# A change to a kernel

A Trainium2 kernel in Tile. Each change is traced through the code before it is run; then its result is given, and at the end why.

## The inputs

From the reference program:

~~~python
D_MODEL = 1024
BATCH = 1
SEQ = 256
DEPTH = 2
CTX_LEN = 256
GRID_W = 64
FN_GROUPS = 4
FN_GROUP_DIM = 128
FN_WIDTH = FN_GROUPS * FN_GROUP_DIM
DA_HEADS = 4
DA_HEAD_DIM = 64
DA_V_DIM = 2 * DA_HEAD_DIM
DA_QK_WIDTH = DA_HEADS * 2 * DA_HEAD_DIM
DA_V_WIDTH = DA_HEADS * DA_V_DIM
DA_Q_BLOCK = 128
NA_HEADS = 8
NA_HEAD_DIM = 64
NA_WIDTH = NA_HEADS * NA_HEAD_DIM
NA_ROWS = 8
NA_COLS = 16
NA_Q_BLOCK_W = 16
NA_K_BLOCK_W = 32
ROPE_THETA = 10000.0
ROPE_AXIS_DIM = DA_HEAD_DIM // 2
N_BRANCH = 3
PROJ_SPLITS = (
    FN_WIDTH,
    FN_WIDTH + DA_QK_WIDTH,
    FN_WIDTH + 2 * DA_QK_WIDTH,
    FN_WIDTH + 2 * DA_QK_WIDTH + DA_V_WIDTH,
    FN_WIDTH + 2 * DA_QK_WIDTH + DA_V_WIDTH + NA_WIDTH,
    FN_WIDTH + 2 * DA_QK_WIDTH + DA_V_WIDTH + 2 * NA_WIDTH,
    FN_WIDTH + 2 * DA_QK_WIDTH + DA_V_WIDTH + 3 * NA_WIDTH,
)
PROJ_WIDTH = PROJ_SPLITS[-1] + N_BRANCH * D_MODEL
D_FF = 2816
CONV_W = 3
N_MOD = 6
NORM_EPS = 1e-6
SUBLN_EPS = 1e-5
NEG_INF = -1e30
def setup_inputs(seed=0):
    out = dict(first_inputs(seed))
    for name, value in second_inputs(seed + 1).items():
        if name != "x":
            out[name + "_2"] = value
    return out
def setup_inputs(seed=0):
    import zlib
    import numpy as np
    out = dict(_drawn_inputs(seed))
    spreads = {}
    factors = {'g_mix': 8.0,
     'g_ffn': 5.57,
     'b_gate': 8.0,
     'lam': 3.034,
     'subln_g': 8.0,
     'rpb': 8.0,
     'conv_b': 5.706,
     'ffn1_norm_2': 4.843,
     'mix_norm_2': 3.89,
     'ffn2_norm_2': 6.025,
     'kv_norm_2': 8.0,
     'nsa_k_norm_2': 8.0,
     'cmp_pos_k_2': 8.0,
     'cmp_pos_v_2': 24.592,
     'nsa_q_norm_2': 8.0}
    for name, (base, spread) in spreads.items():
        noise = np.random.default_rng([zlib.crc32(name.encode()), seed]).standard_normal(out[name].shape)
        drawn = base * np.exp(spread * noise) if base else spread * noise
        out[name] = __import__('jax').numpy.asarray(drawn.astype(out[name].dtype))
    for name, factor in factors.items():
        out[name] = (out[name] * factor).astype(out[name].dtype)
    return out
~~~

## The kernel

This version passes the check below. Parts that the changes do not touch are left out, as marked.

~~~python
import math
from contextlib import ExitStack, contextmanager
import numpy as np
import concourse.bass as bass
from concourse import mybir
F32 = mybir.dt.float32
R32 = mybir.dt.float32r
AF = mybir.ActivationFunctionType
ALU = mybir.AluOpType
AX = mybir.AxisListType
PSUM = bass.MemoryType.PSUM
D = 1024
NT = 256
DFF = 2816
NF = DFF // 128
KD = D // 128
NEG = -1e30
# ... lines 18 to 21 left out
def _consts():
    c = {}
    p = np.arange(128)
    ident = np.eye(128, dtype=np.float32)
    tri_sb = np.where(p[:, None] >= p[None, :], np.float32(NEG), np.float32(0))
    tri_at = np.where(p[None, :] > p[:, None], np.float32(NEG), np.float32(0))
# ... lines 28 to 36 stand in the diff
    b2 = np.concatenate([np.cos(b), -np.sin(b)], 1) / 16
    b2 = b2.reshape(2, 128, 512).transpose(1, 0, 2).reshape(128, 1024)
    c["k_dft"] = np.concatenate([cs, b2], 1).astype(np.float32)
    t = np.arange(NT)
    d = p % 64
    axis, half, f = d // 32, (d // 16) % 2, d % 16
    inv = np.float32(10000.0) ** (-np.arange(16, dtype=np.float32) / 16)
    pos = np.where(axis[:, None] == 0, (t // 64)[None, :], (t % 64)[None, :]).astype(np.float32)
    ang = pos * inv[f][:, None]
    sgn = np.where(half == 0, -1.0, 1.0).astype(np.float32)[:, None]
    inv2 = np.power(np.float32(500000.0), -np.arange(0, 16, 2, dtype=np.float32) / 16)
    rot = d < 16
    ang2 = t[None, :].astype(np.float32) * inv2[d % 8][:, None]
    sgn2 = np.where(d < 8, -1.0, 1.0).astype(np.float32)[:, None]
    cos2 = np.where(rot[:, None], np.cos(ang2), np.float32(1))
    sin2 = np.where(rot[:, None], np.sin(ang2) * sgn2, np.float32(0))
    c["k_rope"] = np.concatenate([np.cos(ang), np.sin(ang) * sgn], 1).astype(np.float32)
    c["k_rope2"] = np.concatenate([cos2, sin2], 1).astype(np.float32)
# ... lines 55 to 58 left out
    na = np.where(ok, np.float32(0), np.float32(NEG))
    ce = np.arange(16) * 16 + 31
    tt = p[:, None, None] + 128 * np.arange(2)[None, :, None]
    cm = np.where(((ce[None, None, :] <= tt) & (np.arange(16) < 15)[None, None, :]) | (tt < 31),
                  np.float32(0), np.float32(NEG)).reshape(128, 32)
    av = (tt[:, :, 0] >= 31).astype(np.float32)
    blkpos = (np.arange(128) % 15) * 16 + 31
    ang3 = blkpos[:, None].astype(np.float32) * inv2[None, :]
    c["k_small"] = np.concatenate([na, cm, av, np.cos(ang3), np.sin(ang3)], 1).astype(np.float32)
    return {n: np.ascontiguousarray(v, dtype=np.float32) for n, v in c.items()}
# ... lines 69 to 81 left out
def _pack_vec(I):
    vec = np.zeros((128, NV), np.float32)
    vec2 = np.zeros((128, NV2), np.float32)
    def put(n, a):
        o, w = VOFF[n]
        (vec2 if n in dict(_VEC2) else vec)[:, o:o + w] = a
    for n in ("b_ada", "g_mix", "g_ffn", "b_gate", "conv_w", "conv_b", "g_final", "ffn1_norm_2",
              "mix_norm_2", "ffn2_norm_2", "kv_norm_2", "subln_g", "c", "c_ctx"):
        put(n, I[n].reshape(-1, 128).T)
    put("qn", np.tile(I["nsa_q_norm_2"].reshape(64), 2)[:, None])
    put("kn", np.tile(I["nsa_k_norm_2"][1:], (1, 2)).T)
    put("pos_k", I["cmp_pos_k_2"].reshape(16, 128).T)
    put("pos_v", I["cmp_pos_v_2"].reshape(16, 128).T)
# ... lines 95 to 98 left out
    put("w2v", np.concatenate([w2v, w2v], 2).reshape(128, 256))
    return vec, vec2
def _pack_stream(I, order):
    out = np.zeros((NCH, CH, 128, 128), np.float32)
# ... lines 103 to 117 left out
def _arrays(I, order):
    A = dict(_consts())
    A["vec"], A["vec2"] = _pack_vec(I)
    x = np.stack([I["x"].reshape(NT, D), I["ctx"].reshape(NT, D)])
    A["xt"] = np.ascontiguousarray(x.reshape(2, NT, KD, 128).transpose(0, 3, 2, 1))
    A["wada"] = np.ascontiguousarray(
        I["w_ada"].reshape(2, KD, 128, 3, 2, 1024).transpose(0, 3, 1, 4, 2, 5)).reshape(96, 128, 1024)
    w1 = np.stack([I["cmp_k_w1_2"], I["cmp_v_w1_2"]]).reshape(2, 4, 4, 128, 256)
    A["cw1"] = np.ascontiguousarray(w1.transpose(0, 1, 3, 2, 4)).reshape(8, 128, 1024)
    r = I["rpb"][:, :, ::-1, ::-1].reshape(2, 8 * 465)
# ... lines 128 to 134 stand in the diff
class _Stop(Exception):
    pass
class Builder:
    def __init__(self, nc, tc, A, out, dbg=None):
        self.nc, self.tc, self.A, self.out, self.dbg = nc, tc, A, out, dbg
        self.order = []
# ... lines 141 to 148 left out
    def pool(self, name, bufs=1, space=None):
        stop = None
        kw = {} if space is None else dict(space=space)
        with self.tc.tile_pool(name=name, bufs=bufs, **kw) as p:
# ... lines 153 to 161 left out
    def ps(self, tag):
        return self.psp.tile([128, 512], F32, tag=tag, name="ps_" + tag, bufs=self.psb[tag])
    def wt(self):
# ... lines 165 to 167 left out
        if i % CH == 0:
            self.raw = self.rawp.tile([128, CH, 128], F32, tag="raw", name="raw")
            nc.sync.dma_start(self.raw, self.A["wst"][i // CH].rearrange("p (c n) -> p c n", n=128))
# ... lines 171 to 177 left out
    def mm3(self, out, sh, sl, mh, ml, start, stop):
        mm = self.nc.tensor.matmul
        mm(out, sh, mh, start=start, stop=False)
        mm(out, sh, ml, start=False, stop=False)
        mm(out, sl, mh, start=False, stop=stop)
    def fm(self, spec, xh, xl, cols, tag="mm"):
# ... lines 184 to 186 left out
        ps = self.ps(tag)
        n = cols.stop - cols.start
        for k in range(kn):
            h, l, s = self.wt()
            self.mm3(ps[:, :n], h[:, s], l[:, s], xh[:, k, cols], xl[:, k, cols], k == 0, k == kn - 1)
        return ps
    def tm(self, spec, xh, xl, ntb, tags=("mm", "mm", "s", "s")):
# ... lines 194 to 196 left out
        mm = self.nc.tensor.matmul
        for k in range(kn):
# ... lines 199 to 201 left out
            for t in range(ntb):
                ah, al = xh[:, k, t * 128:(t + 1) * 128], xl[:, k, t * 128:(t + 1) * 128]
                mm(pss[t], ah, wh, start=k == 0, stop=False)
                mm(pss[t], ah, wl, start=False, stop=False)
                mm(pss[t], al, wh, start=False, stop=k == kn - 1)
        return pss
    def split(self, src, h, l, eng=None):
        self.nc.scalar.copy(h, src)
        (eng or self.nc.vector).tensor_sub(l, src, h.bitcast(F32))
# ... lines 211 to 213 left out
    def rstd(self, acc, dim, eps, tag="t"):
        nc = self.nc
        n = acc.shape[-1] // 128
        ps = self.ps(tag)
# ... lines 218 to 221 left out
        nc.vector.tensor_scalar(m, ps[:, :n], 1.0 / dim, eps, op0=ALU.mult, op1=ALU.add)
        r = self.smp.tile([128, n], F32, tag="rs_r", name="rs_r", bufs=4)
        self.pow_half(r, m)
        return r
    def bcast(self, r, n, tag="t"):
        ps = self.ps(tag)
        for t in range(n):
            self.nc.tensor.matmul(ps[:, t * 128:(t + 1) * 128], r[:, t:t + 1].to_broadcast([128, 128]),
                                  self.ident, start=True, stop=True)
        return ps
    def acc_sq(self, acc, i, src, scale=1.0):
        nc = self.nc
        if i == 0:
            nc.scalar.activation(acc, src, AF.Square, scale=scale)
            return
        sq = self.smp.tile([128, NT], F32, tag="sq", name="sq", bufs=2)
        nc.scalar.activation(sq, src, AF.Square, scale=scale)
        eng = nc.gpsimd if i < 6 else nc.vector
        eng.tensor_add(acc, acc, sq)
    def newacc(self, tag):
        return self.smp.tile([128, NT], F32, tag="acc" + tag, name="acc", bufs=1)
# ... lines 243 to 256 left out
    def load_consts(self):
        nc, A = self.nc, self.A
# ... lines 259 to 262 left out
        self.ident, self.ones = [ksq[:, i * 128:(i + 1) * 128] for i in range(2)]
# ... lines 264 to 274 left out
    def gemv(self, l, g):
        nc = self.nc
        ps = self.ps("g")
        for k in range(KD):
            for hf in range(2):
                raw = self.rawp.tile([128, CH, 128], F32, tag="raw", name="raw")
                r2 = raw.rearrange("p c n -> p (c n)")
# ... lines 282 to 305 left out
        elif g == 1:
            gt = self.cst.tile([128, KD, 2], F32, name=f"gt{l}")
# ... lines 308 to 320 left out
            t = self.smp.tile([128, NT], F32, tag="sq", name="nm_t", bufs=2)
# ... lines 322 to 326 left out
    def first_block(self):
        nc, A = self.nc, self.A
# ... lines 329 to 391 left out
    def fourier(self, l, co, fah, fal):
        nc = self.nc
        ns = 2 if co else 1
        W = ns * NT
        with self.pool("fo") as fp:
            cf = fp.tile([128, 1280], F32, name="dft")
# ... lines 398 to 427 left out
        for t, ps in enumerate(pss):
            self.split(ps, vh[:, t], vl[:, t])
    def branch(self, l, b, wname, xh, xl, js, macc, co, mh=None, ml=None):
        nc = self.nc
        W = 512 if co else NT
        for j in js:
            pg = self.fm(("w_in", l, 0, KD, slice(3584 + b * 1024 + j * 128, 3584 + b * 1024 + (j + 1) * 128)),
                         self.ah, self.al, slice(0, W))
            T = self.smp.tile([128, W], F32, tag="br_t", name="br_t")
# ... lines 437 to 446 left out
    def mixer(self, l, co, accx, accc):
        nc = self.nc
        ns = 2 if co else 1
        W = ns * NT
# ... lines 451 to 487 left out
    def residual(self, ps, g, j, ns, accx, accc, post=None):
# ... lines 489 to 495 left out
    def att_tile(self, shape, dt, tag, bufs=1):
        return self.atp.tile(shape, dt, tag=tag, name=tag, bufs=bufs)
    def rope_mul(self, src, tab, mask, out, scale=None):
# ... lines 499 to 509 left out
    def da_head(self, l, co, h, vh, vl, dbh, dbl):
        nc = self.nc
        ns = 2 if co else 1
        W = ns * NT
        mask = [i ^ 16 for i in range(32)]
        qk = []
        for name, c0, w, sc in (("q", 512, W, 0.125), ("k", 1024, 512, None)):
            ps = self.fm(("w_in", l, 0, KD, slice(c0 + h * 128, c0 + (h + 1) * 128)), self.ah, self.al, slice(0, w))
            th = self.att_tile([128, 512], R32, name + "h", 2)
# ... lines 519 to 530 left out
        qh, ql, kh, kl = qk
        po = self.ps("o")
        for s in range(ns):
# ... lines 534 to 538 left out
            for t in range(2):
                qc = slice(s * NT + t * 128, s * NT + (t + 1) * 128)
                sm = self.att_tile([128, 8], F32, "da_sm", 2)
                P = []
                for m in range(2):
# ... lines 544 to 548 left out
                    nc.scalar.activation(p[:, :n], ps[:, :n], AF.Exp, bias=sm[:, m:m + 1],
                                         accum_out=sm[:, 2 + m:3 + m])
# ... lines 551 to 556 left out
                pt = self.ps("t")
# ... lines 558 to 567 left out
        sq = self.att_tile([128, 512], F32, "P", 3)
# ... lines 569 to 574 left out
    def na_pair(self, l, co, p, vh, vl, nch, ncl):
        nc = self.nc
        ns = 2 if co else 1
        W = ns * NT
        ps = self.fm(("w_in", l, 0, KD, slice(2048 + p * 128, 2048 + (p + 1) * 128)), self.ah, self.al, slice(0, W))
        qh = self.att_tile([128, 512], R32, "qh", 2)
        ql = self.att_tile([128, 512], R32, "ql", 2)
# ... lines 582 to 584 left out
        ps = self.fm(("w_in", l, 0, KD, slice(2560 + p * 128, 2560 + (p + 1) * 128)), self.ah, self.al, slice(0, 512))
        kh = self.att_tile([128, 512], R32, "kh", 2)
        kl = self.att_tile([128, 512], R32, "kl", 2)
        self.split(ps, kh, kl)
        for hh in range(2):
            h = 2 * p + hh
            rr = slice(64 * hh, 64 * hh + 64)
            bm = []
            rp = self.A["rpbf"]
            for qt in range(2):
# ... lines 595 to 602 left out
                nc.gpsimd.tensor_tensor(bm[qt].rearrange("p (a b) -> p a b", a=4),
                                        br[:, ::-1].rearrange("p (a b) -> p a b", a=4),
                                        self.small[:, None, 0:64].to_broadcast([128, 4, 64]), op=ALU.add)
            po = self.ps("o")
            for s in range(ns):
# ... lines 608 to 612 left out
                for t in range(2):
                    qc = slice(s * NT + t * 128, s * NT + (t + 1) * 128)
                    sm = self.att_tile([128, 8], F32, "da_sm", 2)
                    ps = self.ps("s")
                    self.mm3(ps[:, :n], qh[rr, qc], ql[rr, qc], kh[rr, k0:k0 + n], kl[rr, k0:k0 + n], True, True)
                    if s == 0:
                        nc.vector.tensor_add(ps[:, :NT], ps[:, :NT], bm[t])
                    nc.vector.tensor_reduce(sm[:, 0:1], ps[:, :n], axis=AX.X, op=ALU.max, negate=True)
                    P = self.att_tile([128, 512], F32, "P", 3)
                    nc.scalar.activation(P[:, :n], ps[:, :n], AF.Exp, bias=sm[:, 0:1], accum_out=sm[:, 1:2])
                    nc.vector.reciprocal(sm[:, 2:3], sm[:, 1:2])
                    nc.vector.tensor_scalar(P[:, :n], P[:, :n], sm[:, 2:3], None, op0=ALU.mult)
                    pt = self.ps("t")
                    for k in range(nk):
                        nc.tensor.transpose(pt[:, k * 128:(k + 1) * 128], P[:, k * 128:(k + 1) * 128], self.ident)
                    v = pt[:, :n].rearrange("p (k q) -> p k q", q=128)
                    self.split(v, wh[:, :nk, t * 128:(t + 1) * 128], wl[:, :nk, t * 128:(t + 1) * 128])
                for k in range(nk):
                    kt = k + k0 // 128
                    e = slice(p * 128, (p + 1) * 128)
                    self.mm3(po[:, s * NT:(s + 1) * NT], vh[:, kt, e], vl[:, kt, e], wh[:, k], wl[:, k],
                             k == 0, k == nk - 1)
            self.split(po[rr, :W], nch[rr, p, :W], ncl[rr, p, :W])
    def conv_ffn(self, l, co, accx, accc, post=None):
        nc = self.nc
        ns = 2 if co else 1
        W = ns * NT
        nh = NF // ns
        with self.pool("ff") as fp:
            for c in range(ns):
                gh = fp.tile([128, nh, W], R32, tag="gh", name="gh")
                gl = fp.tile([128, nh, W], R32, tag="gl", name="gl")
                for i in range(nh):
                    ab = []
                    for half in range(2):
                        f = half * NF + c * nh + i
                        ps = self.fm(("w_up", l, 0, KD, slice(f * 128, (f + 1) * 128)), self.ah, self.al, slice(0, W))
                        u = fp.tile([128, ns, NT], F32, tag="u" + "ab"[half], name="u", bufs=2)
                        pv = ps[:, :W].rearrange("p (s n) -> p s n", s=ns)
                        w = [self.vec("conv_w", (l * 3 + j) * 44 + f) for j in range(3)]
                        nc.scalar.activation(u, pv, AF.Identity, scale=w[1], bias=self.vec("conv_b", l * 44 + f))
                        nc.vector.scalar_tensor_tensor(u[:, :, 1:], pv[:, :, :-1], w[0], u[:, :, 1:],
                                                       op0=ALU.mult, op1=ALU.add)
                        nc.vector.scalar_tensor_tensor(u[:, :, :-1], pv[:, :, 1:], w[2], u[:, :, :-1],
                                                       op0=ALU.mult, op1=ALU.add)
# ... lines 658 to 660 left out
                    self.split(ab[0], gh[:, i], gl[:, i])
# ... lines 662 to 669 left out
    def prep(self, acc, targets):
        nc = self.nc
        def post(j):
            if acc is not None:
                self.acc_sq(acc, j, self.hx[:, j])
            for gcol, (oh, ol) in targets:
                g = gcol(j)
                nc.scalar.activation(oh[:, j], self.hx[:, j], AF.Identity, scale=g)
# ... lines 678 to 691 left out
        self.nc.scalar.copy(R, self.bcast(r, 2)[:, :NT])
        return R
    def gaincol(self, n, i=0):
        return lambda j: self.vec(n, i * 8 + j)
    def second_block(self, acc1, acc2):
        nc, A = self.nc, self.A
# ... lines 698 to 707 stand in the diff
                nc.tensor.matmul(ps[:, t:t + 1], acc2[:, t * 128:(t + 1) * 128], self.ones[:, 0:1],
                                 start=True, stop=True)
            m = self.smp.tile([128, 2], F32, tag="rs_m", name="rs_m")
            r12 = self.smp.tile([128, 2], F32, tag="rs_r", name="r12", bufs=4)
            nc.vector.tensor_mul(m, r1, r1)
            nc.vector.tensor_mul(m, m, ps[:, 0:2])
            nc.vector.tensor_scalar(m, m, 1.0 / D, 1e-6, op0=ALU.mult, op1=ALU.add)
# ... lines 715 to 738 left out
            self.rope2 = c2.tile([128, 2, NT], F32, name="rope2")
            nc.scalar.dma_start(self.rope2, A["k_rope2"].rearrange("p (c n) -> p c n", c=2))
# ... lines 741 to 751 left out
    def store(self, j):
        nc = self.nc
        ps = self.ps("t")
        for t in range(2):
            nc.tensor.transpose(ps[:, t * 128:(t + 1) * 128], self.hx[:, j, t * 128:(t + 1) * 128], self.ident)
        o = self.smp.tile([128, NT], F32, tag="sq", name="st", bufs=2)
# ... lines 758 to 760 left out
    def swiglu(self, name, l, O, R, post):
        nc = self.nc
        a = slice(0, NT)
        with self.pool("f2") as fp:
            gh = fp.tile([128, NF, NT], R32, name="g2h")
            gl = fp.tile([128, NF, NT], R32, name="g2l")
            for i in range(NF):
                u = []
                for half in range(2):
                    f = half * NF + i
                    ps = self.fm((name + "_w_in_2", l, 0, KD, slice(f * 128, (f + 1) * 128)), *O, a)
                    t = fp.tile([128, NT], F32, tag="u" + "ab"[half], name="u", bufs=2)
# ... lines 773 to 776 left out
                self.split(u[0], gh[:, i], gl[:, i])
            for j in range(KD):
                ps = self.fm((name + "_w_out_2", l, 0, NF, slice(j * 128, (j + 1) * 128)), gh, gl, a)
                nc.vector.scalar_tensor_tensor(self.hx[:, j], ps[:, a], 0.5, self.hx[:, j],
                                               op0=ALU.mult, op1=ALU.add)
# ... lines 782 to 787 left out
    def sb_mixer(self, O, r, R, post):
        nc = self.nc
        with self.pool("sb") as sp:
            T = lambda w, tag, dt=F32, bufs=2: sp.tile([128, w], dt, tag=tag, name=tag, bufs=bufs)
            vh = sp.tile([128, 2, D], R32, name="vh")
            vl = sp.tile([128, 2, D], R32, name="vl")
            oh = sp.tile([128, KD, NT], R32, name="oh")
            ol = sp.tile([128, KD, NT], R32, name="ol")
            for hf in range(2):
                c = slice(hf * 512, (hf + 1) * 512)
                pss = self.tm(("sb_w_qkv_2", 0, 0, KD, slice(2048 + hf * 512, 2048 + (hf + 1) * 512)), *O, 2)
                for t, ps in enumerate(pss):
                    ins = nc.scalar.activation(vh[:, t, c], ps, AF.Identity, scale=r[:, t:t + 1])
                    nc.vector.scalar_tensor_tensor(vl[:, t, c], ps, r[:, t:t + 1], vh[:, t, c].bitcast(F32),
# ... lines 802 to 808 stand in the diff
                                 *O, slice(0, NT))
                    f = T(NT, "f")
                    if i == 0:
                        nc.vector.scalar_tensor_tensor(f, ps[:, :NT], sc, R, op0=ALU.mult, op1=ALU.mult)
                    else:
                        nc.vector.tensor_mul(f, ps[:, :NT], R)
# ... lines 815 to 821 stand in the diff
                    z = self.ps("s")
                    self.mm3(z[:, 0:256], kh[rr, 0:128], kl[rr, 0:128], qh[rr], ql[rr], True, True)
                    self.mm3(z[:, 256:384], kh[rr, 128:256], kl[rr, 128:256], qh[rr, 128:256], ql[rr, 128:256],
                             True, True)
                    zm, a = T(384, "zm"), T(384, "a")
                    nc.vector.tensor_add(zm, z[:, :384], self.mask_sb)
                    nc.vector.scalar_tensor_tensor(a, zm, -1.0, zm, op0=ALU.mult, op1=ALU.max)
                    nc.scalar.activation(a, a, AF.Exp, scale=-1.0)
                    nc.scalar.activation(a, a, AF.Ln, bias=1.0)
                    nc.vector.scalar_tensor_tensor(a, zm, 0.0, a, op0=ALU.max, op1=ALU.add)
                    E = self.ps("tg"[hh])
                    nc.tensor.matmul(E[:, 0:256], self.suff, a[:, 0:256], start=True, stop=False)
                    nc.tensor.matmul(E[:, 128:256], self.ones, a[:, 256:384], start=False, stop=True)
                    nc.tensor.matmul(E[:, 256:384], self.suff, a[:, 256:384], start=True, stop=True)
                    nc.vector.tensor_sub(zm, zm, E[:, :384])
                    nc.scalar.activation(zm, zm, AF.Exp)
                    wh, wl = T(384, "wth", R32), T(384, "wtl", R32)
                    self.split(zm, wh, wl, nc.gpsimd)
                    e = slice(p * 128, (p + 1) * 128)
                    o = hh * 256
                    self.mm3(po[:, o:o + 256], vh[:, 0, e], vl[:, 0, e], wh[:, 0:256], wl[:, 0:256], True, False)
                    self.mm3(po[:, o + 128:o + 256], vh[:, 1, e], vl[:, 1, e], wh[:, 256:384], wl[:, 256:384],
                             False, True)
                for hh in range(2):
                    rr = slice(64 * hh, 64 * hh + 64)
                    self.split(po[rr, hh * 256:(hh + 1) * 256], oh[rr, p], ol[rr, p])
            self.out_proj("sb_w_out_2", oh, ol, post)
    def rope_part(self, src, out, T):
        nc = self.nc
        mask = [i ^ 8 if i < 16 else i for i in range(32)]
        sh, t1 = T(NT, "rp_s"), T(NT, "rp_1")
        nc.vector.stream_shuffle(sh, src, mask)
# ... lines 854 to 861 stand in the diff
        return ps
    def nsa_kv(self, O, r, R):
        nc = self.nc
        kp = self.kvp
        a = slice(0, NT)
        KKh = kp.tile([128, 4, 2, NT], R32, name="KKh")
        KKl = kp.tile([128, 4, 2, NT], R32, name="KKl")
# ... lines 869 to 876 stand in the diff
            T = lambda w, tag, dt=F32, bufs=2: tp.tile([128, w], dt, tag=tag, name=tag, bufs=bufs)
            v2 = T(448, "v2", bufs=1)
            nc.scalar.dma_start(v2, self.A["vec2"][:, 512:960])
            kn0, w2k, w2v = v2[:, 0:64], v2[:, 64:192], v2[:, 192:448]
            X2 = []
            for w in range(2):
                x2 = tp.tile([128, 5, NT], F32, name=f"x2{w}")
# ... lines 884 to 886 left out
                for q in range(2):
                    ps = unit(w * 256 + q * 128)
                    f = T(NT, "f")
# ... lines 890 to 892 left out
                        nc.scalar.copy(x2[0:64, 2 * q + hf], s)
                        nc.vector.tensor_copy(x2[64:128, 2 * q + hf, 0:255], s[:, 1:256])
            for b, i in ((0, 2), (1, 4)):
                for q in range(2):
                    ps = unit(i * 256 + q * 128)
# ... lines 898 to 904 stand in the diff
                    rb = T(256, "rb")
                    nc.vector.tensor_copy(rb.rearrange("p (a d) -> p a d", d=64),
                                          r4[:, :, None].to_broadcast([128, 4, 64]))
                    pr = self.ps("t")
                    for t in range(2):
                        c = slice(t * 128, (t + 1) * 128)
                        nc.tensor.matmul(pr[:, c], rb[:, c], self.ident, start=True, stop=True)
                    nc.vector.scalar_tensor_tensor(f, f, self.vec("kn", b), pr[:, a], op0=ALU.mult, op1=ALU.mult)
                    kr = T(NT, "sq")
                    self.rope_part(f, kr, T)
                    for hf in range(2):
                        s, o = slice(64 * hf, 64 * hf + 64), slice(64 - 64 * hf, 128 - 64 * hf)
                        g = 2 * q + hf
                        self.split(kr[s], KKh[s, g, b], KKl[s, g, b])
                        nc.scalar.copy(KKh[o, g, b], kr[s])
                        nc.vector.tensor_copy(KKl[o, g, b], KKl[s, g, b].bitcast(F32))
            cols = list(range(768, 1024)) + list(range(1280, 1536))
            for t, ps in enumerate(self.tm(("nsa_w_kv_2", 0, 0, KD, cols), *O, 2)):
                pv = ps.rearrange("p (g d) -> p g d", d=64)
                for c in (slice(0, 64), slice(64, 128)):
                    nc.scalar.activation(V2h[:, t, :, c], pv, AF.Identity, scale=r[:, t:t + 1])
                    nc.vector.scalar_tensor_tensor(V2l[:, t, :, c], pv, r[:, t:t + 1],
                                                   V2h[:, t, :, c].bitcast(F32), op0=ALU.mult, op1=ALU.subtract)
            nc.vector.memset(KC, 0.0)
            for w in range(2):
                hps = [self.ps("s") for _ in range(2)]
                for q in range(4):
                    raw = self.rawp.tile([128, CH, 128], F32, tag="raw", name="raw")
                    rw = raw.rearrange("p (l a) n -> p l (a n)", l=4)
                    nc.sync.dma_start(rw, self.A["cw1"][w * 4 + q].rearrange("p (l n) -> p l n", l=4))
                    for l in range(4):
                        lp = 4 * q + l
                        mv = X2[w][:, :, 2 * lp:2 * lp + 225:16]
# ... lines 938 to 962 stand in the diff
                    nc.tensor.matmul(po[0:N, 0:64], hid[:, ht, 0:N], w2k[:, ht * 64:(ht + 1) * 64],
                                     start=ht == 0, stop=ht == 1)
                kc, kn, kr, t1 = T(64, "kc"), T(64, "kn_"), T(128, "kr"), T(32, "t1")
                s1 = T(4, "s1")
                nc.vector.tensor_copy(kc[0:N], po[0:N, 0:64])
                nc.scalar.activation(kn[0:N], kc[0:N], AF.Square, accum_out=s1[0:N, 0:1])
                nc.vector.tensor_scalar(s1[0:N, 1:2], s1[0:N, 0:1], 1.0 / 64, 1e-6, op0=ALU.mult, op1=ALU.add)
# ... lines 970 to 972 left out
                cs, sn = self.small[0:N, 98:106], self.small[0:N, 106:114]
                x1, x2 = kn[0:N, 0:8], kn[0:N, 8:16]
                tt = [t1[0:N, 8 * i:8 * i + 8] for i in range(4)]
                nc.vector.tensor_mul(tt[0], x1, cs)
                nc.vector.tensor_mul(tt[1], x2, sn)
                nc.vector.tensor_mul(tt[2], x2, cs)
# ... lines 979 to 983 left out
                pt = self.ps("t")
                nc.tensor.transpose(pt[:, 0:N], kr[0:N], self.ident[0:N, 0:N])
                nc.vector.tensor_copy(KC[:, :, 0:15], pt[:, 0:N].rearrange("p (g c) -> p g c", g=4))
    def nsa_mixer(self, O, r, post):
        nc = self.nc
        a = slice(0, NT)
        KKh, KKl, V2h, V2l, KC, VCh, VCl = self.kvs
        cmask = self.small[:, 64:96].rearrange("p (t c) -> p t c", t=2)
        with self.pool("ns") as sp:
            T = lambda w, tag, dt=F32, bufs=2, p=128: sp.tile([p, w], dt, tag=tag, name=tag, bufs=bufs)
            oh = sp.tile([128, KD, NT], R32, name="oh")
            ol = sp.tile([128, KD, NT], R32, name="ol")
            rh = T(6, "rh", bufs=1)
# ... lines 997 to 1000 left out
            gf = T(NT, "gf", bufs=1)
            nc.vector.tensor_copy(gf[0:48], ps[0:48, a])
            pt = self.ps("t")
            gt = sp.tile([128, 2, 3, 16], F32, name="gt")
            for t in range(2):
                nc.tensor.transpose(pt[:, t * 48:(t + 1) * 48], gf[0:48, t * 128:(t + 1) * 128],
                                    self.ident[0:48, 0:48])
                nc.scalar.activation(gt[:, t].rearrange("p b h -> p (b h)"), pt[:, t * 48:(t + 1) * 48], AF.Tanh,
                                     scale=rh[:, t:t + 1])
# ... lines 1010 to 1022 stand in the diff
                                            op0=ALU.mult, op1=ALU.add)
                self.pow_half(rq[:, 0:4], m)
                for t in range(2):
# ... lines 1026 to 1083 stand in the diff
                    v = lambda V, t: V[:, t, b * 4 + g]
                    self.mm3(po2, v(V2h, 0), v(V2l, 0), PTh[:, b, :, 0:256], PTl[:, b, :, 0:256], b == 0, False)
# ... lines 1086 to 1092 stand in the diff
            self.out_proj("nsa_w_out_2", oh, ol, post)
def make(nc, dbg=None):
    A = {n: nc.dram_tensor(n, s, F32, kind="ExternalInput").ap() for n, s in SHAPES.items()}
    out = nc.dram_tensor("out_0_dram", (1, NT, D), F32, kind="ExternalOutput").ap()
    d = None
    if dbg:
        d = (dbg[0], nc.dram_tensor("dbg", dbg[1], F32, kind="ExternalOutput").ap())
    import concourse.tile as _tile
    with _tile.TileContext(nc) as tc:
        b = Builder(nc, tc, A, out, d)
# ... lines 1103 to 1109 left out
    I = {n: np.ascontiguousarray(v) for n, v in inputs.items()}
    r = _run(nc, [_arrays(I, b.order)], core_ids=[0])
    return r.results[0]["out_0_dram"]
~~~

## The check

Each version is built for the chip and then run in the instruction-level simulator with its race detector on. The run must end, and the outputs must be finite and agree with the reference within bounds. A version can fail by a data race, a semaphore race, a deadlock, NaN or inf, wrong values, a read of memory that it has not written, or a refusal by the build. The simulator fills memory that was never written with NaN and refuses most reads of bytes that still belong to an earlier tile. Tile gives a tile its slot at its first write; tiles of one tag take their slots in the order in which the code first writes them, while other ready work may be reordered; a deadlock over slots is found when the kernel is built.

## Change 1, to the kernel above

~~~diff
--- before.py
+++ after.py
@@ -28,9 +28,10 @@
     suff = (p[:, None] >= p[None, :]).astype(np.float32)
     ones = np.ones((128, 128), np.float32)
     blk = (p[:, None] // 64 == np.arange(2)[None, :]).astype(np.float32)
+    vmask = (p[:, None] // 16 == p[None, :] // 64).astype(np.float32)
     mask_sb = np.concatenate([tri_sb, np.zeros((128, 128), np.float32), tri_sb], 1)
     c["k_sq"] = np.concatenate([ident, ones], 1)
-    c["k_sq2"] = np.concatenate([suff, tri_at, mask_sb, blk], 1)
+    c["k_sq2"] = np.concatenate([suff, tri_at, mask_sb, blk, vmask], 1)
     a = 2 * np.pi * np.outer(np.arange(128), np.arange(128)) / 128
     cs = np.concatenate([np.cos(a), np.sin(a)], 1) / math.sqrt(128)
     b = 2 * np.pi * (np.outer(np.arange(256), np.arange(256)) % 256) / 256
@@ -128,7 +129,7 @@
     A["rpbf"] = np.ascontiguousarray(np.pad(r, ((0, 0), (64, 64))))
     A["wst"] = _pack_stream(I, order)
     return A
-SHAPES = dict(k_sq=(128, 256), k_sq2=(128, 642), k_dft=(128, 1280), k_rope=(128, 512), k_rope2=(128, 512),
+SHAPES = dict(k_sq=(128, 256), k_sq2=(128, 770), k_dft=(128, 1280), k_rope=(128, 512), k_rope2=(128, 512),
               k_small=(128, 114), vec=(128, NV), vec2=(128, NV2),
               xt=(2, 128, KD, NT), wada=(96, 128, 1024), cw1=(8, 128, 1024), rpbf=(2, 8 * 465 + 128),
               wst=(NCH, 128, CH * 128))
@@ -698,10 +699,14 @@
         with ExitStack() as st:
             e = st.enter_context
             c2 = e(self.pool("c2"))
-            ksq2 = c2.tile([128, 642], F32, name="ksq2")
+            ksq2 = c2.tile([128, 770], F32, name="ksq2")
             nc.scalar.dma_start(ksq2, A["k_sq2"])
             self.suff, self.tri = ksq2[:, 0:128], ksq2[:, 128:256]
-            self.mask_sb, self.blk = ksq2[:, 256:640], ksq2[:, 640:642]
+            self.mask_sb, self.blk, self.vmask = ksq2[:, 256:640], ksq2[:, 640:642], ksq2[:, 642:770]
+            self.identr = c2.tile([128, 128], R32, name="identr")
+            self.trir = c2.tile([128, 128], R32, name="trir")
+            nc.vector.tensor_copy(self.identr, self.ident)
+            nc.vector.tensor_copy(self.trir, ksq2[:, 128:256])
             r1 = self.rstd(acc1, D, 1e-6)
             ps = self.ps("t")
             for t in range(2):
@@ -802,7 +807,7 @@
                                                    op0=ALU.mult, op1=ALU.subtract)
             with self.tc.issue_after(ins.ins):
                 nc.scalar.preload_act_table_set("natural_log_exp_and_others")
-            for p in range(8):
+            def unit(p):
                 qk = []
                 for i, sc in ((0, 0.125), (1, 1.0)):
                     ps = self.fm(("sb_w_qkv_2", 0, 0, KD, slice(i * D + p * 128, i * D + (p + 1) * 128)),
@@ -815,7 +820,12 @@
                     h, l = T(NT, f"h{i}", R32), T(NT, f"l{i}", R32)
                     self.split(f, h, l, nc.gpsimd)
                     qk += [h, l]
-                qh, ql, kh, kl = qk
+                return qk
+            nxt = unit(0)
+            for p in range(8):
+                qh, ql, kh, kl = nxt
+                if p < 7:
+                    nxt = unit(p + 1)
                 po = self.ps("o")
                 for hh in range(2):
                     rr = slice(64 * hh, 64 * hh + 64)
@@ -854,8 +864,7 @@
         nc.gpsimd.tensor_mul(t1, src, self.rope2[:, 0])
         nc.vector.tensor_mul(sh, sh, self.rope2[:, 1])
         nc.vector.tensor_add(out, t1, sh)
-    def head_sums(self, sq):
-        ps = self.ps("g")
+    def head_sums(self, sq, ps):
         for t in range(2):
             self.nc.tensor.matmul(ps[:, 2 * t:2 * t + 2], sq[:, t * 128:(t + 1) * 128], self.blk,
                                   start=True, stop=True)
@@ -869,8 +878,8 @@
         V2h = kp.tile([128, 2, 8, 128], R32, name="V2h")
         V2l = kp.tile([128, 2, 8, 128], R32, name="V2l")
         KC = kp.tile([128, 4, 16], F32, name="KC")
-        VCh = kp.tile([16, 512], R32, name="VCh")
-        VCl = kp.tile([16, 512], R32, name="VCl")
+        VCh = kp.tile([32, 512], R32, name="VCh")
+        VCl = kp.tile([32, 512], R32, name="VCl")
         self.kvs = KKh, KKl, V2h, V2l, KC, VCh, VCl
         unit = lambda c0: self.fm(("nsa_w_kv_2", 0, 0, KD, slice(c0, c0 + 128)), *O, a)
         with self.pool("kvt") as tp:
@@ -898,7 +907,7 @@
                     f, sq = T(NT, "f"), T(NT, "sq")
                     nc.vector.tensor_mul(f, ps[:, a], R)
                     nc.scalar.activation(sq, f, AF.Square)
-                    pm = self.head_sums(sq)
+                    pm = self.head_sums(sq, ps[:, 256:512])
                     m, r4 = T(4, "m"), T(4, "r4")
                     nc.vector.tensor_scalar(m, pm[:, 0:4], 1.0 / 64, 1e-6, op0=ALU.mult, op1=ALU.add)
                     self.pow_half(r4, m)
@@ -938,25 +947,32 @@
                         for ht in range(2):
                             nc.tensor.matmul(hps[ht][:, 0:75].rearrange("p (g c) -> p g c", g=5),
                                              rw[:, l, ht * 128:(ht + 1) * 128], mv, start=lp == 0, stop=lp == 15)
-                hid = tp.tile([128, 2, 64], F32, tag="hid", name="hid")
+                hid = tp.tile([128, 2, 128], F32, tag="hid", name="hid")
                 nc.vector.memset(hid, 0.0)
-                hv = hid.rearrange("p t (g c) -> p t g c", c=16)[:, :, :, 0:15] if w else \
-                    hid[:, :, 0:60].rearrange("p t (g c) -> p t g c", c=15)
+                if w:
+                    h5 = hid.rearrange("p t (g u c) -> p t g u c", u=2, c=16)
+                    hvs = [h5[:, :, :, u, 0:15] for u in range(2)]
+                else:
+                    hvs = [hid[:, :, 0:60].rearrange("p t (g c) -> p t g c", c=15)]
                 for ht in range(2):
                     bc, xb, th = T(1, "bc"), T(60, "xb"), T(60, "th")
                     nc.vector.tensor_copy(bc, hps[ht][:, 60:61])
                     nc.vector.tensor_scalar(xb, hps[ht][:, 0:60], bc, 0.5, op0=ALU.add, op1=ALU.mult)
                     nc.scalar.activation(th, xb, AF.Tanh)
                     v3 = lambda x: x.rearrange("p (g c) -> p g c", g=4)
-                    nc.vector.scalar_tensor_tensor(hv[:, ht], v3(th), 1.0, v3(xb),
-                                                   op0=ALU.add, op1=ALU.mult)
+                    for hv in hvs:
+                        nc.vector.scalar_tensor_tensor(hv[:, ht], v3(th), 1.0, v3(xb), op0=ALU.add, op1=ALU.mult)
                 po = self.ps("o")
                 if w == 1:
                     for g in range(4):
                         for ht in range(2):
-                            nc.tensor.matmul(po[0:16, g * 128:(g + 1) * 128], hid[:, ht, 16 * g:16 * g + 16],
+                            nc.tensor.matmul(po[0:32, g * 128:(g + 1) * 128], hid[:, ht, 32 * g:32 * g + 32],
                                              w2v[:, ht * 128:(ht + 1) * 128], start=ht == 0, stop=ht == 1)
-                    self.split(po[0:16], VCh, VCl)
+                    vc = T(512, "vc", bufs=1)
+                    nc.vector.tensor_tensor(vc[0:32].rearrange("p (g n) -> p g n", g=4),
+                                            po[0:32].rearrange("p (g n) -> p g n", g=4),
+                                            self.vmask[0:32, None, :].to_broadcast([32, 4, 128]), op=ALU.mult)
+                    self.split(vc[0:32], VCh, VCl)
                     continue
                 N = 60
                 for ht in range(2):
@@ -1010,13 +1026,13 @@
             nc.vector.tensor_scalar(gt, gt, 1.0, 0.5, op0=ALU.add, op1=ALU.mult)
             for t in range(2):
                 nc.vector.tensor_scalar(gt[:, t, 2], gt[:, t, 2], self.small[:, 96 + t:97 + t], None, op0=ALU.mult)
-            for p in range(8):
-                g = p // 2
+            def unit(p):
                 ps = self.fm(("nsa_w_in_2", 0, 0, KD, slice(p * 128, (p + 1) * 128)), *O, a)
                 sq, qg, qf = T(NT, "sq"), T(NT, "qg"), T(NT, "qf")
                 nc.scalar.activation(sq, ps[:, a], AF.Square)
                 nc.scalar.activation(qg, ps[:, a], AF.Identity, scale=self.vec("qn"))
-                pm = self.head_sums(sq)
+                pm = ps[:, 256:260]
+                self.head_sums(sq, ps[:, 256:512])
                 m, rq = T(4, "m"), T(8, "rq")
                 for t in range(2):
                     nc.vector.tensor_scalar(m[:, 2 * t:2 * t + 2], pm[:, 2 * t:2 * t + 2], rh[:, 2 + t:3 + t], 1e-6,
@@ -1026,58 +1042,79 @@
                     c = slice(2 * t, 2 * t + 2)
                     nc.vector.tensor_scalar(rq[:, c], rq[:, c], r[:, t:t + 1], 0.125, op0=ALU.mult, op1=ALU.mult)
                 nc.vector.tensor_scalar(rq[:, 4:8], rq[:, 0:4], -1.0, None, op0=ALU.mult)
-                nrq = rq[:, 4:8].rearrange("p (t h) -> p t h", t=2)
                 self.rope_part(qg, qf, T)
                 qh, ql = T(NT, "qh", R32), T(NT, "ql", R32)
                 self.split(qf, qh, ql, nc.gpsimd)
+                return qf, qh, ql, rq
+            nxt = unit(0)
+            for p in range(8):
+                g = p // 2
+                qf, qh, ql, rq = nxt
+                if p < 7:
+                    nxt = unit(p + 1)
+                nrq = rq[:, 4:8].rearrange("p (t h) -> p t h", t=2)
+                prq = rq[:, 0:4].rearrange("p (t h) -> p t h", t=2)
                 PTh = sp.tile([128, 2, 2, 384], R32, tag="PTh", name="PTh", bufs=2)
                 PTl = sp.tile([128, 2, 2, 384], R32, tag="PTl", name="PTl", bufs=2)
-                CTh = sp.tile([16, 2, NT], R32, tag="CTh", name="CTh", bufs=1)
-                CTl = sp.tile([16, 2, NT], R32, tag="CTl", name="CTl", bufs=1)
+                CTh, CTl = T(NT, "CTh", R32, 1, 32), T(NT, "CTl", R32, 1, 32)
+                mx = sp.tile([128, 2, 4, 2, 3], F32, tag="mx", name="mx", bufs=2)
+                nm, sm, cf = mx[:, :, 1], mx[:, :, 2], mx[:, :, 3]
                 for hh in range(2):
                     h = 2 * p + hh
                     rr = slice(64 * hh, 64 * hh + 64)
                     A, B = (self.ps("s"), self.ps("s")) if hh == 0 else (self.ps("mm"), self.ps("mm"))
                     A2 = A[:, 0:256].rearrange("p (b n) -> p b n", b=2)
-                    Ac = A[:, 256:288].rearrange("p (t c) -> p t c", t=2)
                     B2 = B.rearrange("p (b n) -> p b n", b=2)
+                    tri = self.trir[:, None, :].to_broadcast([128, 2, 128])
                     self.mm3(A2, qh[rr, 0:128], ql[rr, 0:128], KKh[rr, g, :, 0:128], KKl[rr, g, :, 0:128],
-                             True, True)
-                    for t in range(2):
-                        nc.tensor.matmul(Ac[:, t], qf[rr, t * 128:(t + 1) * 128], KC[rr, g], start=True, stop=True)
-                    self.mm3(B2, qh[rr, 128:256], ql[rr, 128:256], KKh[rr, g], KKl[rr, g], True, True)
-                    tb = self.tri[:, None, :].to_broadcast([128, 2, 128])
-                    nc.vector.tensor_add(A2, A2, tb)
-                    nc.vector.tensor_add(Ac, Ac, cmask)
-                    nc.vector.tensor_add(B2[:, :, 128:256], B2[:, :, 128:256], tb)
-                    mx = sp.tile([128, 4, 2, 3], F32, tag="mx", name="mx", bufs=2)
-                    mm, nm, sm, cf = [mx[:, i] for i in range(4)]
-                    nc.vector.tensor_reduce(mm[:, 0, 0:2], A2, axis=AX.X, op=ALU.max)
-                    nc.vector.tensor_reduce(mm[:, :, 2], Ac, axis=AX.X, op=ALU.max)
-                    nc.vector.tensor_reduce(mm[:, 1, 0:2], B2, axis=AX.X, op=ALU.max)
-                    nc.vector.tensor_mul(nm, mm, nrq[:, :, hh][:, :, None].to_broadcast([128, 2, 3]))
-                    PA, PB = T(288, "PA"), T(512, "PB")
-                    srcs = [(PA[:, 0:128], A[:, 0:128], 0, 0), (PA[:, 128:256], A[:, 128:256], 0, 1),
-                            (PA[:, 256:272], A[:, 256:272], 0, 2), (PA[:, 272:288], A[:, 272:288], 1, 2),
-                            (PB[:, 0:256], B[:, 0:256], 1, 0), (PB[:, 256:512], B[:, 256:512], 1, 1)]
-                    for d, s, t, b in srcs:
-                        nc.scalar.activation(d, s, AF.Exp, scale=rq[:, 2 * t + hh:2 * t + hh + 1],
-                                             bias=nm[:, t, b:b + 1], accum_out=sm[:, t, b:b + 1])
-                    nc.vector.reciprocal(cf, sm)
-                    nc.vector.tensor_mul(cf, cf, gt[:, :, :, h])
-                    for d, c, n in ((PA[:, 0:256], cf[:, 0, 0:2], 128), (PA[:, 256:288], cf[:, :, 2], 16),
-                                    (PB, cf[:, 1, 0:2], 256)):
+                             True, False)
+                    nc.tensor.matmul(A2, self.identr, tri, start=False, stop=True)
+                    if hh == 0:
+                        Ac = A[:, 256:320].rearrange("p (t h c) -> p t h c", t=2, h=2)
+                        for t in range(2):
+                            for h2 in range(2):
+                                r2 = slice(64 * h2, 64 * h2 + 64)
+                                nc.tensor.matmul(Ac[:, t, h2], qf[r2, t * 128:(t + 1) * 128], KC[r2, g],
+                                                 start=True, stop=True)
+                        cs, cm = sp.tile([128, 2, 2, 16], F32, tag="cs", name="cs", bufs=2), T(4, "cm")
+                        bc = lambda x: x[:, :, :, None].to_broadcast([128, 2, 2, 16])
+                        cm2 = cm.rearrange("p (t h) -> p t h", t=2)
+                        nc.vector.tensor_add(cs, Ac, cmask[:, :, None, :].to_broadcast([128, 2, 2, 16]))
+                        nc.vector.tensor_reduce(cm2, cs, axis=AX.X, op=ALU.max)
+                        nc.gpsimd.tensor_sub(cs, cs, bc(cm2))
+                        nc.gpsimd.tensor_mul(cs, cs, bc(prq))
+                        nc.scalar.activation(cs, cs, AF.Exp)
+                        nc.vector.tensor_reduce(sm[:, :, :, 2].rearrange("p h t -> p t h"), cs, axis=AX.X, op=ALU.add)
+                    self.mm3(B2, qh[rr, 128:256], ql[rr, 128:256], KKh[rr, g], KKl[rr, g], True, False)
+                    nc.tensor.matmul(B2[:, :, 128:256], self.identr, tri, start=False, stop=True)
+                    mm = mx[:, hh, 0, :, 0:2]
+                    nc.vector.tensor_reduce(mm[:, 0], A2, axis=AX.X, op=ALU.max)
+                    nc.vector.tensor_reduce(mm[:, 1], B2, axis=AX.X, op=ALU.max)
+                    nc.vector.tensor_mul(nm[:, hh, :, 0:2], mm, nrq[:, :, hh][:, :, None].to_broadcast([128, 2, 2]))
+                    PA, PB = T(256, "PA"), T(512, "PB")
+                    for t, d, s, n in ((0, PA, A, 128), (1, PB, B, 256)):
+                        for b in range(2):
+                            nc.scalar.activation(d[:, b * n:(b + 1) * n], s[:, b * n:(b + 1) * n], AF.Exp,
+                                                 scale=prq[:, t, hh:hh + 1], bias=nm[:, hh, t, b:b + 1],
+                                                 accum_out=sm[:, hh, t, b:b + 1])
+                    nc.vector.reciprocal(cf[:, hh], sm[:, hh])
+                    nc.vector.tensor_mul(cf[:, hh], cf[:, hh], gt[:, :, :, h])
+                    for d, c, n in ((PA, cf[:, hh, 0, 0:2], 128), (PB, cf[:, hh, 1, 0:2], 256)):
                         d = d.rearrange("p (b n) -> p b n", b=2)
                         nc.gpsimd.tensor_tensor(d, d, c[:, :, None].to_broadcast([128, 2, n]), op=ALU.mult)
+                    if hh == 1:
+                        nc.gpsimd.tensor_mul(cs, cs, bc(cf[:, :, :, 2].rearrange("p h t -> p t h")))
                     for b, tag in ((0, "t"), (1, "g")):
                         pt = self.ps(tag)
                         for i, s in enumerate((PA[:, b * 128:(b + 1) * 128], PB[:, b * 256:b * 256 + 128],
                                                PB[:, b * 256 + 128:b * 256 + 256])):
                             nc.tensor.transpose(pt[:, i * 128:(i + 1) * 128], s, self.ident)
-                        nc.tensor.transpose(pt[0:16, 384:512], PA[:, 256 + 16 * b:272 + 16 * b], self.ident)
+                        if hh == 1:
+                            nc.tensor.transpose(pt[0:32, 384:512], cs[:, b].rearrange("p h c -> p (h c)"), self.ident)
                         self.split(pt[:, 0:384], PTh[:, b, hh], PTl[:, b, hh])
-                        c = slice(b * 128, (b + 1) * 128)
-                        self.split(pt[0:16, 384:512], CTh[:, hh, c], CTl[:, hh, c])
+                        if hh == 1:
+                            c = slice(b * 128, (b + 1) * 128)
+                            self.split(pt[0:32, 384:512], CTh[:, c], CTl[:, c])
                 po = self.ps("o")
                 po2 = po.rearrange("p (h n) -> p h n", h=2)
                 for b in range(2):
@@ -1086,7 +1123,8 @@
                     self.mm3(po2[:, :, 128:256], v(V2h, 1), v(V2l, 1), PTh[:, b, :, 256:384], PTl[:, b, :, 256:384],
                              False, False)
                 gc = slice(g * 128, (g + 1) * 128)
-                self.mm3(po2, VCh[:, gc], VCl[:, gc], CTh, CTl, False, True)
+                tw = lambda x: x[:, None, :].to_broadcast([32, 2, NT])
+                self.mm3(po2, VCh[:, gc], VCl[:, gc], tw(CTh), tw(CTl), False, True)
                 for hh in range(2):
                     rr = slice(64 * hh, 64 * hh + 64)
                     self.split(po[rr, hh * 256:(hh + 1) * 256], oh[rr, p], ol[rr, p])
~~~

### Trace

1. The hunks in order.
- `_consts`, `SHAPES`, `ksq2`: new `vmask` [128,128], `k_sq2` grows from 642 to 770 columns. New R32 tiles `identr` and `trir` in pool `c2`, written by VectorE copies.
- `sb_mixer`: the q/k projection becomes `unit(p)`, issued one trip ahead. Tags `f`, `h0`, `l0`, `h1`, `l1` (bufs 2), PSUM tag `mm`.
- `head_sums` writes into a passed PSUM slice, not a `g` tile.
- `nsa_kv`: `VCh`/`VCl` go to 32 partitions, `head_sums` targets `ps[:, 256:512]`, `hid` goes to [128,2,128] with a duplicated value half, new `vc` masked by `vmask`.
- `nsa_mixer`: `unit(p)` one trip ahead (tags `sq`, `qg`, `qf`, `m`, `rq`, `qh`, `ql`). `CTh`/`CTl` become [32,256], `mx` becomes [128,2,4,2,3]. `tri` is added by an accumulating matmul. Compressed scores for both heads go to `A[:, 256:320]`, then `cs`.
- Last `mm3`: moving operand `tw(CTh)`, contraction over 32 partitions.

2. Constants. 128+128+384+2+128 = 770, and `ksq2[:, 642:770]` is `vmask`. On partitions 0..31, `p//16 == n//64` keeps columns 0..63 for rows 0..15 and columns 64..127 for rows 16..31. `identr` and `trir` are written before either mixer reads them. The offsets agree.

3. Lookahead in `sb_mixer`. Do two slots hold? `h0` takes slot 0 for p=0 and slot 1 for p=1. `unit(2)` is written in trip 1, after every trip-0 reader in program order, so it waits on instructions that need nothing later. Trip 7 issues no unit. The weight stream still runs p=0..7 in order. No cycle forms.

4. Lookahead in `nsa_mixer`. `qf`, `qh`, `ql`, `rq` follow the two-slot pattern of step 3. Tag `mm` in trip p: the `ps` of `unit(p+1)`, then `A` and `B` of `hh == 1`. That `ps` is last read inside the unit (`qg`, `pm`), ahead of `A` and `B`, and the old code already held `A` and `B` together. `cs` and `mx` live within one trip with bufs 2. The `psb` counts are left out, but the live count per tag does not rise.

5. `head_sums` in the projection's bank. Its `start=True` matmuls write columns 256..259 after `fm` has closed its group on columns 0..255. The Trainium skill, "PSUM — Partial Sum Buffer", states that a first matmul clears the written-bits of the bank and leaves the data. `qg` and `f` therefore still read valid sums, and nothing accumulates there later. Accesses by different engines to one PSUM tile are serialised by Tile. `pm[:, 0:4]` in `nsa_kv` is the returned slice, columns 256..259. Closed.

6. Mask by matmul. `mm3(A2, ..., True, False)` sets the bits on columns 0..255, then `matmul(A2, self.identr, tri, start=False, stop=True)` adds ident.T @ tri = tri to both b. The `Ac` matmuls with `start=True` come after that group has stopped, and matmuls write PSUM in issue order. `B` is another tile, where the mask lands on columns 128..255 and 384..511, all set by its `mm3`. -1e30 is finite, and the diagonal is unmasked, so each row maximum is finite.

7. Compressed value path. `h5[:, :, :, u, 0:15]` writes the same hidden values at columns 32g+16u+c, and `memset(hid, 0.0)` covers c=15. For g=3 the stationary slice is `hid[:, ht, 96:128]`. `po[0:32]` times `vmask` gives row (u,c) nonzero only in columns 64u..64u+63. `cs[:, b]` flattened as (h c) transposes to rows 16h+c. The last `mm3` yields head 0 on partitions 0..63 and head 1 on 64..127 in both column halves, and `po[rr, hh * 256:(hh + 1) * 256]` picks the matching one. `vc` is read only on rows 0..31, which are written. The arithmetic matches.

8. `mx` reads. `sm[:, :, :, 2]` is written for both heads at `hh == 0`, and `sm[:, hh, t, 0:2]` by `accum_out`, before `reciprocal(cf[:, hh], sm[:, hh])`. `cf[:, :, :, 2]` is read at `hh == 1` after both halves exist. `nm[..., 2]` is never read. The softmax exp((x − max)·rq) equals the old form, and its sum is at least 1. The new GpSimd instructions touch only SBUF (`cs`, `cm`, `rq`, `cf`); the PSUM read of `Ac` is on VectorE. No unwritten byte is read.

9. The four `Ac` matmuls at `hh == 0`:
`nc.tensor.matmul(Ac[:, t, h2], qf[r2, t * 128:(t + 1) * 128], KC[r2, g], start=True, stop=True)`
- t=0, h2=0: operands on partitions 0..63, output columns 256..271, partitions 0..127.
- t=0, h2=1: operands on partitions 64..127, columns 272..287.
- t=1, h2=0: partitions 0..63, columns 288..303.
- t=1, h2=1: partitions 64..127, columns 304..319.
All four land in bank `A` on all four quadrants. The Trainium skill, "TensorE: Matmul & The Clock Gate", states that the row tile follows the operands' start partition and that matmuls on different row groups run concurrently, starting a few ns apart. In-order completion does not keep their writes apart in time.

10. Does anything separate them? In the old code every matmul into `A` used the same `rr`, and the other head had its own bank (`s` against `mm`). The new loop alternates row tiles 0 and 64 into one bank, 16 fp32 columns each. The Trainium skill, "PSUM — Partial Sum Buffer", states that different row tiles must not access one bank at the same time, that software has to synchronise them, and that such a pair raises the collision error at four or more columns. Tile gives two TensorE instructions queue order only. The h2=0 and h2=1 matmuls are neighbours on the queue. Both read `qf` and `KC`, which are ready before the first of them, so no other engine's instruction falls between them. The conflict is met at p=0, t=0 and again in every trip.

11. Remaining places. The step-0 moving operands `tri` and `tw(...)` repeat along a middle dimension with a contiguous inner run, at 256 and 512 output columns, within one bank. Whether the builder accepts them is not decided by printed lines. The transpose into `pt[0:32, 384:512]` starts at partition 0 like its neighbours. SBUF growth is a few KiB per partition (512 B in `ksq2`, 1 KiB for `identr` and `trir`, 2 KiB for `vc`, 512 B in `hid`), and the total cannot be formed.

12. Weighing. Steps 2 to 8 close. Step 10 is a fault certain on every schedule: adjacent matmuls from two row tiles write the same bank and quadrants with no semaphore. A refusal at build over space or a broadcast operand would come earlier but is only possible. The version is expected to fail with a PSUM bank conflict on `A` in the first trip of `nsa_mixer`.

Verdict before the run: it fails with a data race (chance of passing: 14 in 100).

### Result

The version failed with a data race.

~~~text
PsumBankConflict: PSUM bank conflict (core 0): PE WRITE(ps_s_22795) and the earlier PE WRITE(ps_s_22795) both use PSUM bank 5, partitions 0-31, and nothing orders them: the earlier instruction is PE instruction #14121 and engine PE is only synchronized with PE instructions through #14113. PSUM collision: two Tensor Engine matmuls from different row tiles (stationary operands at SBUF partitions 0 and 64, tiling mode 64x128) write the same PSUM bank quadrant (partitions 0-127 and 0-127) without ordering. The PE array runs different row tiles of one tiling mode concurrently; on trn2 this is NRT error 1004 (PSUM_COLLISION) at 4 or more fp32 columns per matmul and silently wrong sums at 1-2 columns.
Prior Instruction I-22801 :  PE Matmult out=[dt.float32@ps_s_22795_set+256:[[512, 128], [1, 16]]] in=[dt.float32@KC_19710_set:[[64, 64], [1, 16]], dt.float32@qf_22711_set:[[256, 64], [1, 128]]] start_tensor_calc=True stop_tensor_calc=True tile_size=(64, 128) tile_position=(0, 0) 
Current Instruction I-22802 :  PE Matmult out=[dt.float32@ps_s_22795_set+272:[[512, 128], [1, 16]]] in=[dt.float32@KC_19710_set+4096:[[64, 64], [1, 16]], dt.float32@qf_22711_set+16384:[[256, 64], [1, 128]]] start_tensor_calc=True stop_tensor_calc=True tile_size=(64, 128) tile_position=(64, 0) 
~~~

## Trying a fix

Steps 9 and 10 of the trace found this fault. I-22801 and I-22802 are the `t=0` pair, `h2=0` and `h2=1`: tile positions (0, 0) and (64, 0), columns 256 and 272 of `ps_s_22795`, bank 5. A repair must give each row tile its own bank; tag `t` serves head 1.

~~~diff
--- before.py
+++ after.py
@@ -1071,14 +1071,15 @@
                     nc.tensor.matmul(A2, self.identr, tri, start=False, stop=True)
                     if hh == 0:
-                        Ac = A[:, 256:320].rearrange("p (t h c) -> p t h c", t=2, h=2)
+                        Ac = [x.rearrange("p (t c) -> p t c", t=2) for x in (A[:, 256:288], self.ps("t")[:, 0:32])]
                         for t in range(2):
                             for h2 in range(2):
                                 r2 = slice(64 * h2, 64 * h2 + 64)
-                                nc.tensor.matmul(Ac[:, t, h2], qf[r2, t * 128:(t + 1) * 128], KC[r2, g],
+                                nc.tensor.matmul(Ac[h2][:, t], qf[r2, t * 128:(t + 1) * 128], KC[r2, g],
                                                  start=True, stop=True)
                         cs, cm = sp.tile([128, 2, 2, 16], F32, tag="cs", name="cs", bufs=2), T(4, "cm")
                         bc = lambda x: x[:, :, :, None].to_broadcast([128, 2, 2, 16])
                         cm2 = cm.rearrange("p (t h) -> p t h", t=2)
-                        nc.vector.tensor_add(cs, Ac, cmask[:, :, None, :].to_broadcast([128, 2, 2, 16]))
+                        for h2 in range(2):
+                            nc.vector.tensor_add(cs[:, :, h2], Ac[h2], cmask)
                         nc.vector.tensor_reduce(cm2, cs, axis=AX.X, op=ALU.max)
                         nc.gpsimd.tensor_sub(cs, cs, bc(cm2))
~~~

Bank `A` now takes head matmuls from row tile 0 only, and the `t` tile takes only those from row tile 64. The two additions fill all of `cs`, so the merged softmax stays. The extra `t` tile is released after its addition, before the transposes into tag `t` need it, even with one slot. No new SBUF space is used. The remaining risk is a later fault in the trip that the conflict hid, such as a value error in the compressed path. Chance of passing: 85 in 100.

The patched version passed the check.

The pass confirms that the conflict was the shared bank and shows no later fault that the check can find; the patched version was not run on a chip. "A repair must give each row tile its own bank" is too strict: a wait that orders the two row tiles' writes would also remove the conflict. It cures the fault and keeps the merged softmax. It gives up the single addition over both heads and takes one more tile of tag `t` per trip. "Bank `A` now takes head matmuls from row tile 0 only" holds at `hh == 0`; at `hh == 1`, `A` takes row tile 64.

## Why change 1 failed

The Trainium skill, "PSUM — Partial Sum Buffer", decides it: different row tiles must not write one bank at the same time, and software has to order them. A chip would be harmed, since these matmuls are wide enough for the collision error. Before the change, `qf[rr, ...]` and `KC[rr, g]` kept each tile `A` to one row tile. The 128-row `self.identr` matmul still neighbours 64-row ones there; on a chip that is not run.

The trace in hindsight. Steps 9 and 10 decided it and hold. The `KC` offsets give g=0, so the trip is likely p=0.

Step 11's doubts are settled for the build: it accepted the space and the broadcast operands `tri` and `tw(...)`, since the program ran. Step 4 rested on the left-out `psb` counts; no slot deadlock was found, in the patched version either, which takes one more `t` tile. Step 6 checked the mask matmul for written-bits and finite values and did not test it against its 64-row neighbours; the patched version keeps it and passes. The trace named no second fault, and none appeared.

To carry over. When a change gathers matmuls with operands at different start partitions (here 0 and 64) into one PSUM tile, list the row tile and bank of each matmul into that tile. Disjoint columns and queue order do not separate two row tiles of one tiling mode, so give each its own PSUM tile, or order their writes with a wait.
